# A change to a kernel

A Trainium2 kernel in Tile for eight cores. Each change is traced through the code before it is run; then its result is given, and at the end why.

## The inputs

From the reference program:

~~~python
D_MODEL = 1024
BATCH = 1
SEQ = 1024
DEPTH = 2
HEAD_DIM = 64
N_DIFF_HEADS = 6
DIFF_QK_DIM = HEAD_DIM // 2
N_GQA_HEADS = 6
N_GQA_KV_HEADS = 2
GQA_GROUP = N_GQA_HEADS // N_GQA_KV_HEADS
N_MEM_HEADS = 4
N_MEM = 256
GRID_W = 64
Q_BLOCK = 128
ROPE_THETA = 10000.0
NORM_EPS = 1e-6
DIFF_W = N_DIFF_HEADS * HEAD_DIM
GQA_W = N_GQA_HEADS * HEAD_DIM
GQA_KV_W = N_GQA_KV_HEADS * HEAD_DIM
MEM_W = N_MEM_HEADS * HEAD_DIM
D_MIX = DIFF_W + GQA_W + MEM_W
IN_SIZES = [DIFF_W, DIFF_W, DIFF_W, DIFF_W, GQA_W, GQA_KV_W, GQA_KV_W, GQA_W, MEM_W, MEM_W]
D_IN = sum(IN_SIZES)
IN_OFFSETS = [int(v) for v in np.cumsum(IN_SIZES)[:-1]]
kernel_name = "hybrid_diffattn_axialgqa_memxattn_encoder"
_drawn_inputs = setup_float32
def setup_float32(seed: int = 0) -> dict:
    key = jax.random.key(0)
    ks = jax.random.split(key, 14)
    f32 = jnp.float32
    n = jax.random.normal
    return {
        "x": n(ks[0], (BATCH, SEQ, D_MODEL), f32),
        "mem": n(ks[1], (BATCH, N_MEM, D_MODEL), f32),
        "pre_norm": 1.0 + 0.02 * n(ks[2], (DEPTH, D_MODEL), f32),
        "w_in": n(ks[3], (DEPTH, D_MODEL, D_IN), f32) * D_MODEL ** -0.5,
        "diff_lambda": 0.1 * n(ks[4], (DEPTH, 4, DIFF_QK_DIM), f32),
        "diff_subln": 1.0 + 0.02 * n(ks[5], (DEPTH, HEAD_DIM), f32),
        "gqa_q_norm": 1.0 + 0.02 * n(ks[6], (DEPTH, HEAD_DIM), f32),
        "gqa_k_norm": 1.0 + 0.02 * n(ks[7], (DEPTH, HEAD_DIM), f32),
        "mem_norm": 1.0 + 0.02 * n(ks[8], (DEPTH, D_MODEL), f32),
        "w_mem_kv": n(ks[9], (DEPTH, D_MODEL, 2 * MEM_W), f32) * D_MODEL ** -0.5,
        "w_out": n(ks[10], (DEPTH, D_MIX, D_MODEL), f32) * D_MIX ** -0.5,
        "post_norm": 1.0 + 0.02 * n(ks[11], (DEPTH, D_MODEL), f32),
    }
def setup_float32(seed=0):
    import zlib
    import numpy as np
    out = dict(_drawn_inputs(seed))
    spreads = {}
    factors = {'gqa_q_norm': 8.0,
     'gqa_k_norm': 8.0,
     'mem_norm': 8.0,
     'diff_lambda': 4.883,
     'diff_subln': 8.0}
    for name, (base, spread) in spreads.items():
        noise = np.random.default_rng([zlib.crc32(name.encode()), seed]).standard_normal(out[name].shape)
        drawn = base * np.exp(spread * noise) if base else spread * noise
        out[name] = __import__('jax').numpy.asarray(drawn.astype(out[name].dtype))
    for name, factor in factors.items():
        out[name] = (out[name] * factor).astype(out[name].dtype)
    return out
def setup_inputs():
    return {k: jnp.asarray(v).astype(jnp.bfloat16) for k, v in setup_float32(0).items()}
~~~

## The kernel

This version passes the check below.

~~~python
import math
from contextlib import ExitStack
import numpy as np
import concourse.bass as bass
from concourse import mybir
F32 = mybir.dt.float32
BF = mybir.dt.bfloat16
FP16 = mybir.dt.float16
AF = mybir.ActivationFunctionType
ALU = mybir.AluOpType
AX = mybir.AxisListType
GROUPS = [list(range(8))]
EPS = 1e-6
DW = 384 + 390
GW = 256 + 130
MW = 260
BIG, TINY = 1e30, 1e-20
def input_shard_spec():
    every = ("core_a", "core_b", "hbm")
    return {
        "x": (None, every, None),
        "mem_norm": ("core_a", None),
        "w_mem_kv": ("core_a", None, ("core_b", "hbm")),
    }
def _tables():
    t = np.arange(1024)
    inv = 10000.0 ** (-np.arange(0, 32, 2, dtype=np.float64) / 32)
    def cs(pos):
        a = pos[:, None] * inv[None, :]
        return np.cos(a), np.sin(a)
    lc, ls = cs(t)
    rc, rs = cs(t // 64)
    cc, s_c = cs(t % 64)
    iskey = ((t // 128) % 4 < 2).astype(np.float64)[:, None]
    out = np.concatenate([lc, lc, -ls, ls, rc, rc, cc, cc, -rs, rs, -s_c, s_c, iskey, 1.0 - iskey], axis=1)
    return np.ascontiguousarray(out.astype(np.float32))
def kernel(tc, ins, outs):
    nc = tc.nc
    out = outs[0]
    V, S, P, T = nc.vector, nc.scalar, nc.gpsimd, nc.tensor
    def bc(ap, axis, n):
        a = ap.unsqueeze(axis)
        shape = list(a.shape)
        shape[axis] = n
        return a.to_broadcast(shape)
    table = nc.inline_tensor(_tables(), name="rope_table")
    eyes = nc.inline_tensor(np.eye(128, dtype=np.float16), name="eye_table")
    with ExitStack() as es:
        cp = es.enter_context(tc.sbuf_pool(name="consts", bufs=1))
        wp = es.enter_context(tc.sbuf_pool(name="weights", bufs=1))
        sb = es.enter_context(tc.sbuf_pool(name="work", bufs=2))
        pp = es.enter_context(tc.psum_pool(name="psum", bufs=1))
        ET = mybir.EngineType
        es.enter_context(tc.manual_schedule(engines={ET.PE, ET.Activation, ET.DVE, ET.SP}))
        def ps_s(dt=F32):
            return pp.tile([128, 512 if dt == F32 else 1024], dt, tag="s", bufs=3, name="ps_s")
        def ps_st():
            return pp.tile([128, 2, 512], F32, tag="st", bufs=2, name="ps_st")
        def ps_pv():
            return pp.tile([128, 512], F32, tag="pv", bufs=1, name="ps_pv")
        x0 = cp.tile([128, 1024], BF, name="x0")
        nc.sync.dma_start(out=x0[:], in_=ins["x"][0, :, :])
        ident = cp.tile([128, 128], FP16, name="ident")
        nc.scalar.dma_start(out=ident[:], in_=eyes[:, :])
        gpre_r = cp.tile([16, 128], BF, name="gpre_r")
        nc.scalar.dma_start(out=gpre_r[:], in_=ins["pre_norm"][:, :].rearrange("l (k p) -> (l k) p", p=128))
        pid = nc.gpsimd.partition_id()
        rope = cp.tile([128, 194], F32, name="rope")
        P.dma_start(out=rope[:], in_=table[bass.ds(pid * 128, 128), :])
        srcs = [ins["w_in"][l, :, :].rearrange("(k p) c -> p k c", p=128) for l in range(2)]
        cols = {
            "dk": (384, 768),
            "dv": (768, 1152),
            "dq": (0, 384),
            "g": (1920, 2176),
            "gq": (1536, 1920),
            "m": (2560, 3072),
            "dg": (1152, 1536),
            "gg": (2176, 2560),
        }
        def load_w(l, nm):
            lo, hi = cols[nm]
            t = wp.tile([128, 8, hi - lo], BF, tag="w" + nm, name="w" + nm)
            nc.sync.dma_start(out=t[:], in_=srcs[l][:, :, lo:hi])
            ws[l][nm] = t
        def load_wout(l):
            t = wp.tile([128, 8, 1024], BF, tag="wout", name="wout")
            nc.sync.dma_start(out=t[:], in_=ins["w_out"][l, :, :].rearrange("(k p) c -> p k c", p=128))
            wout.append(t)
        ws = [{}, {}]
        wout = []
        for nm in ("dk", "dv", "dq"):
            load_w(0, nm)
        gmem_r = cp.tile([8, 128], BF, name="gmem_r")
        nc.scalar.dma_start(out=gmem_r[:], in_=ins["mem_norm"][0, :].rearrange("(k p) -> k p", p=128))
        gkn = cp.tile([128, 2, 64], BF, name="gkn")
        nc.scalar.dma_start(out=gkn[:], in_=ins["gqa_k_norm"][:, :].partition_broadcast(128))
        gqn = cp.tile([128, 2, 64], BF, name="gqn")
        nc.scalar.dma_start(out=gqn[:], in_=ins["gqa_q_norm"][:, :].partition_broadcast(128))
        sln = cp.tile([128, 2, 64], BF, name="sln")
        nc.scalar.dma_start(out=sln[:], in_=ins["diff_subln"][:, :].partition_broadcast(128))
        dlm = cp.tile([128, 2, 4, 32], BF, name="dlm")
        nc.scalar.dma_start(out=dlm[:], in_=ins["diff_lambda"][:, :, :].partition_broadcast(128))
        load_w(0, "g")
        memt = cp.tile([128, 2, 1024], BF, name="memt")
        nc.sync.dma_start(out=memt[:], in_=ins["mem"][0, :, :].rearrange("(t p) d -> p t d", p=128))
        wmem = cp.tile([128, 8, 128], BF, name="wmem")
        gpost = cp.tile([128, 2, 1024], BF, name="gpost")
        gate_scr = cp.tile([1, 4], FP16, name="gate_scr")
        def hold_loads(src):
            nc.sync.dma_start(out=gate_scr[0:1, 0:2], in_=src)
        mhalf = cp.tile([128, 8], F32, name="mhalf")
        P.memset(mhalf[:], -0.5)
        pd_ = cp.tile([128, DW], FP16, name="pd_")
        pg_ = cp.tile([128, GW], FP16, name="pg_")
        P.memset(pd_[:, 384:], 1.0)
        qbd = cp.tile([128, 3, 4, 128], FP16, name="qbd")
        V.memset(qbd[:], 0.0)
        identb = cp.tile([128, 128], BF, name="identb")
        V.tensor_copy(identb[:], ident[:])
        def rsqrt(ss, n, scale, tag):
            a = sb.tile([128, n], F32, tag=tag + "a", name=tag + "a")
            P.tensor_scalar(a[:], ss, scale, EPS, ALU.mult, ALU.add)
            r = sb.tile([128, n], F32, tag=tag + "r", name=tag + "r")
            P.tensor_tensor(r[:], a[:], mhalf[:, :n], ALU.pow)
            return r
        gT = cp.tile([128, 16], F32, name="gT")
        pt = ps_s(BF)
        T.transpose(pt[:, :16], gpre_r[:], identb[:16, :16])
        V.tensor_copy(gT[:], pt[:, :16])
        lcos = cp.tile([128, 32], FP16, name="lcos")
        lsin = cp.tile([128, 32], FP16, name="lsin")
        acos = rope[:, 64:128]
        asin = rope[:, 128:192]
        ident32 = cp.tile([128, 128], F32, name="ident32")
        ones16 = cp.tile([128, 128], FP16, name="ones16")
        ones32 = cp.tile([1, 128], F32, name="ones32")
        qg = cp.tile([128, 6, 128], FP16, name="qg")
        qm = cp.tile([128, 2, 2, 128], FP16, name="qm")
        pm = cp.tile([128, MW], FP16, name="pm")
        vm = cp.tile([128, MW], FP16, name="vm")
        subg = cp.tile([128, 2, 64], F32, name="subg")
        neglam = cp.tile([128, 2], F32, name="neglam")
        def axial_tables(g, l, scale, nm):
            c = cp.tile([128, 64], FP16, name=f"c_{nm}{l}")
            s = cp.tile([128, 64], FP16, name=f"s_{nm}{l}")
            gf = cp.tile([128, 64], F32, name=f"g_{nm}{l}")
            P.tensor_scalar(gf[:], g[:, l, :], scale, 0.0, ALU.mult, ALU.add)
            P.tensor_tensor(c[:], acos, gf[:], ALU.mult)
            s4 = s[:].rearrange("p (b t d) -> p b t d", b=2, t=2)
            a4 = asin.rearrange("p (b t d) -> p b t d", b=2, t=2)
            g4 = gf[:].rearrange("p (b t d) -> p b t d", b=2, t=2)
            P.tensor_tensor(s4[:, :, 0, :], a4[:, :, 0, :], g4[:, :, 1, :], ALU.mult)
            P.tensor_tensor(s4[:, :, 1, :], a4[:, :, 1, :], g4[:, :, 0, :], ALU.mult)
            return c, s
        big = cp.tile([128, 8 * (DW + GW)], FP16, name="big")
        dall = big[:, 0 : 8 * DW].rearrange("p (r f) -> p r f", r=8)
        gall = big[:, 8 * DW :].rearrange("p (r f) -> p r f", r=8)
        mall = cp.tile([128, 8, MW], FP16, name="mall")
        junk = cp.tile([128, 1024], FP16, name="junk")
        def gather(dst, src):
            with tc.collective(replica_groups=GROUPS, shared_outs=[dst], sems=1) as c:
                inc = c.remote_dma_broadcast_einops(dst, src, remote_sem=c.sems[0], repeat="R p f -> S p R f")
                c.wait_inc(c.sems[0], inc, acquire=[dst])
        def proj(hT, w):
            p = ps_s()
            n = w.shape[2]
            for k in range(8):
                T.matmul(p[:, 0:n], lhsT=hT[:, k, :], rhs=w[:, k, :], start=(k == 0), stop=(k == 7))
            return p
        def rope_lin(xs, nb, o):
            x4 = xs.rearrange("p (b t d) -> p b t d", b=nb, t=2)
            t1 = sb.tile([128, nb, 32], FP16, tag="r1", name="r1")
            t2 = sb.tile([128, nb, 2, 16], FP16, tag="r2", name="r2")
            V.tensor_tensor(t1[:], xs.rearrange("p (b d) -> p b d", b=nb), bc(lcos[:], 1, nb), ALU.mult)
            V.tensor_tensor(t2[:, :, 0, :], x4[:, :, 1, :], bc(lsin[:, 0:16], 1, nb), ALU.mult)
            V.tensor_tensor(t2[:, :, 1, :], x4[:, :, 0, :], bc(lsin[:, 16:32], 1, nb), ALU.mult)
            V.tensor_tensor(o, t1[:].rearrange("p b d -> p (b d)"), t2[:].rearrange("p b t d -> p (b t d)"), ALU.add)
        def rope_axial_a(xs, nh, tab, tag):
            c, s = tab
            sq = sb.tile([128, nh, 64], F32, tag="sq", name="sq")
            x3 = xs.rearrange("p (h d) -> p h d", h=nh)
            V.tensor_tensor(sq[:], x3, x3, ALU.mult)
            ss = sb.tile([128, nh], F32, tag="hss", name="hss")
            V.tensor_reduce(ss[:], sq[:], AX.X, ALU.add)
            r = rsqrt(ss[:], nh, 1.0 / 64, "h" + tag)
            t1 = sb.tile([128, nh, 64], FP16, tag="r1", name="r1")
            t2 = sb.tile([128, nh, 2, 2, 16], FP16, tag="r2", name="r2")
            x5 = xs.rearrange("p (h b t d) -> p h b t d", h=nh, b=2, t=2)
            s4 = s[:].rearrange("p (b t d) -> p b t d", b=2, t=2)
            V.tensor_tensor(t1[:], x3, bc(c[:], 1, nh), ALU.mult)
            for t in range(2):
                V.tensor_tensor(t2[:, :, :, t, :], x5[:, :, :, 1 - t, :], bc(s4[:, :, t, :], 1, nh), ALU.mult)
            t3 = sb.tile([128, nh, 64], FP16, tag="r3", name="r3")
            V.tensor_tensor(t3[:], t1[:], t2[:].rearrange("p h b t d -> p h (b t d)"), ALU.add)
            return t3, r
        def rope_axial_b(tr, o):
            V.tensor_tensor(o, tr[0][:], bc(tr[1][:], 2, 64), ALU.mult)
        def flip(src, cuts, dt=FP16):
            p = ps_s(dt)
            for i, (lo, hi) in enumerate(cuts):
                T.transpose(p[0 : hi - lo, i * 128 : (i + 1) * 128], src[:, lo:hi], ident[:])
            return p
        G128 = [(i * 128, (i + 1) * 128) for i in range(4)]
        G64 = [(i * 64, (i + 1) * 64) for i in range(6)]
        hm = cp.tile([128, 2, 8, 128], FP16, name="hm")
        gM = cp.tile([128, 8], F32, name="gM")
        mn = cp.tile([128, 2, 1024], FP16, name="mn")
        def mem_norms():
            ss = cp.tile([128, 2], F32, name="mss")
            for t in range(2):
                S.activation(junk[:], memt[:, t, :], AF.Square, accum_out=ss[:, t : t + 1])
            r = rsqrt(ss[:], 2, 1.0 / 1024, "mr")
            pt = ps_s(BF)
            T.transpose(pt[:, :8], gmem_r[:], identb[:8, :8])
            V.tensor_copy(gM[:], pt[:, :8])
            for t in range(2):
                V.tensor_scalar(mn[:, t, :], memt[:, t, :], r[:, t : t + 1], None, ALU.mult)
        def mem_flip(t, half):
            p = flip(mn[:, t, half * 512 : half * 512 + 512], G128)
            V.tensor_tensor(
                hm[:, t, half * 4 : half * 4 + 4, :],
                p[:, 0:512].rearrange("p (k t) -> p k t", k=4),
                bc(gM[:, 4 * half : 4 + 4 * half], 2, 128),
                ALU.mult,
            )
        def mem_proj():
            p = ps_s()
            for t in range(2):
                for k in range(8):
                    T.matmul(
                        p[:, t * 128 : (t + 1) * 128],
                        lhsT=hm[:, t, k, :],
                        rhs=wmem[:, k, :],
                        start=(k == 0),
                        stop=(k == 7),
                    )
            S.copy(
                vm[:].rearrange("p (g d) -> p g d", g=4)[:, :, 0:64],
                p[:, 0:256].rearrange("p (g d) -> p g d", g=4),
            )
            P.tensor_scalar(pm[:], vm[:], rope[:, 193:194], 0.0, ALU.mult, ALU.add)
            pk = ps_s()
            for k in range(8):
                T.matmul(pk[:, 0:256], lhsT=wmem[:, k, :], rhs=hm[:, :, k, :], start=(k == 0), stop=(k == 7))
            V.scalar_tensor_tensor(pm[:, 0:256], pk[:, 0:256], rope[:, 192:193], pm[:, 0:256], ALU.mult, ALU.add)
            gather(mall[:], pm[:])
        class Layer:
            pass
        def begin(L, l, xt, idt, dt):
            L.l, L.xt = l, xt
            L.w = ws[l]
            ss = sb.tile([128, 1], F32, tag="ss", name="ss")
            S.activation(junk[:], xt[:], AF.Square, accum_out=ss[:])
            L.hT = sb.tile([128, 8, 128], FP16, tag="hT", bufs=1, name="hT")
            for half in range(2):
                p = ps_s(dt)
                for j in range(4):
                    k = half * 4 + j
                    T.transpose(p[:, j * 128 : (j + 1) * 128], xt[:, k * 128 : (k + 1) * 128], idt[:])
                V.tensor_tensor(
                    L.hT[:, half * 4 : half * 4 + 4, :],
                    p[:, 0:512].rearrange("p (k t) -> p k t", k=4),
                    bc(gT[:, 8 * l + 4 * half : 8 * l + 4 * half + 4], 2, 128),
                    ALU.mult,
                )
            L.rstd = rsqrt(ss[:], 1, 1.0 / 1024, "rx")
            L.half_r = sb.tile([128, 1], F32, tag="half_r", name="half_r")
            P.tensor_scalar(L.half_r[:], L.rstd[:], 0.5, 0.0, ALU.mult, ALU.add)
            L.raw = sb.tile([128, 1024], FP16, tag="raw", bufs=1, name="raw")
            L.th = sb.tile([128, 1024], FP16, tag="th", bufs=1, name="th")
            L.gate = sb.tile([128, 1024], FP16, tag="gate", bufs=1, name="gate")
            L.mixed = sb.tile([128, 1024], FP16, tag="mixed", bufs=1, name="mixed")
            L.od = sb.tile([128, 12, 65], F32, tag="od", bufs=1, name="od")
        def diff_kv_1(L):
            p = proj(L.hT, L.w["dk"])
            xdk = sb.tile([128, 384], FP16, tag="xdk", name="xdk")
            S.activation(xdk[:], p[:, 0:384], AF.Copy, scale=L.rstd[:])
            L.kd = sb.tile([128, 384], FP16, tag="kd", name="kd")
            rope_lin(xdk[:], 12, L.kd[:])
        def diff_kv_2(L):
            p = proj(L.hT, L.w["dv"])
            S.activation(
                pd_[:, 384:].rearrange("p (h d) -> p h d", h=6)[:, :, 0:64],
                p[:, 0:384].rearrange("p (h d) -> p h d", h=6),
                AF.Copy,
                scale=L.rstd[:],
            )
        def diff_kv_3(L):
            p = flip(L.kd, G128[:3])
            V.tensor_copy(pd_[:, 0:384], p[:, 0:384])
            gather(dall, pd_[:])
        def diff_q_1(L):
            p = proj(L.hT, L.w["dq"])
            xdq = sb.tile([128, 384], FP16, tag="xdk", name="xdq")
            S.activation(xdq[:], p[:, 0:384], AF.Copy, scale=L.rstd[:])
            L.qd = sb.tile([128, 384], FP16, tag="kd", name="qd")
            rope_lin(xdq[:], 12, L.qd[:])
        def diff_q_2(L):
            p = flip(L.qd, G128[:3])
            for j in range(4):
                (V.tensor_copy if j % 2 else S.copy)(
                    qbd[32 * j : 32 * j + 32, :, j, :],
                    p[32 * j : 32 * j + 32, 0:384].rearrange("p (g q) -> p g q", g=3),
                )
        def gqa_kv_1(L):
            p = proj(L.hT, L.w["g"])
            xk = sb.tile([128, 128], FP16, tag="xk", name="xk")
            S.activation(xk[:], p[:, 0:128], AF.Copy, scale=L.rstd[:])
            S.activation(
                pg_[:, 256:].rearrange("p (h d) -> p h d", h=2)[:, :, 0:64],
                p[:, 128:256].rearrange("p (h d) -> p h d", h=2),
                AF.Copy,
                scale=L.rstd[:],
            )
            L.kg = sb.tile([128, 128], FP16, tag="kg", name="kg")
            L.kr = rope_axial_a(xk[:], 2, tabs[L.l][1], "k")
        def gqa_kv_2(L):
            rope_axial_b(L.kr, L.kg[:].rearrange("p (h d) -> p h d", h=2))
        def gqa_kv_3(L):
            p = flip(L.kg, G64[:2])
            V.tensor_copy(pg_[0:64, 0:256], p[0:64, 0:256])
            gather(gall, pg_[:])
        def gqa_q_1(L):
            p = proj(L.hT, L.w["gq"])
            xgq = sb.tile([128, 384], FP16, tag="xgq", name="xgq")
            S.activation(xgq[:], p[:, 0:384], AF.Copy, scale=L.rstd[:])
            L.gq = sb.tile([128, 384], FP16, tag="gq", name="gq")
            L.qr = rope_axial_a(xgq[:], 6, tabs[L.l][0], "q")
        def gqa_q_2(L):
            rope_axial_b(L.qr, L.gq[:].rearrange("p (h d) -> p h d", h=6))
        def gqa_q_3(L):
            p = flip(L.gq, G64)
            V.tensor_copy(qg[0:64, :, :], p[0:64, 0:768].rearrange("p (h q) -> p h q", h=6))
        def gating(L, p, lo, hi):
            S.activation(L.th[:, lo:hi], p, AF.Tanh, scale=L.half_r[:])
            V.tensor_scalar(L.raw[:, lo:hi], p, L.half_r[:], None, ALU.mult)
            V.scalar_tensor_tensor(L.gate[:, lo:hi], L.th[:, lo:hi], 1.0, L.raw[:, lo:hi], ALU.add, ALU.mult)
        def mem_q_1(L):
            p = proj(L.hT, L.w["m"])
            L.xmq = sb.tile([128, 256], FP16, tag="xmq", name="xmq")
            S.activation(L.xmq[:], p[:, 0:256], AF.Copy, scale=L.rstd[:])
            gating(L, p[:, 256:512], 768, 1024)
        def mem_q_2(L):
            p = flip(L.xmq, G128[:2])
            for j in range(2):
                V.tensor_copy(
                    qm[64 * j : 64 * j + 64, :, j, :],
                    p[64 * j : 64 * j + 64, 0:256].rearrange("p (h q) -> p h q", h=2),
                )
        def diff_gate(L):
            p = proj(L.hT, L.w["dg"])
            gating(L, p[:, 0:384], 0, 384)
            g6 = L.gate[:, 0:384].rearrange("p (h d) -> p h d", h=6)
            P.tensor_tensor(g6, g6, bc(subg[:, L.l, :], 1, 6), ALU.mult)
        def gqa_gate(L):
            p = proj(L.hT, L.w["gg"])
            gating(L, p[:, 0:384], 384, 768)
        def values(po, pe, kt2, n, v):
            for u in range(2):
                kt = 2 * kt2 + u
                for j in range(n):
                    T.matmul(
                        po[:, j * 65 : (j + 1) * 65],
                        lhsT=pe[:, u, j * 128 : (j + 1) * 128],
                        rhs=v(kt, j),
                        start=(kt == 0 and j == 0),
                        stop=(kt == 7 and j == n - 1),
                        skip_group_check=True,
                    )
        def diff_values(g):
            return lambda kt, j: dall[:, kt, 384 + (2 * g + j // 2) * 65 : 384 + (2 * g + j // 2) * 65 + 65]
        def diff_attention(L, groups, filler):
            steps = [(g, kt2) for g in groups for kt2 in range(4)]
            pes, pos = {}, {}
            def scores(g, kt2):
                st = ps_st()
                for u in range(2):
                    T.matmul(
                        st[:, u, :],
                        lhsT=dall[:, 2 * kt2 + u, g * 128 : (g + 1) * 128],
                        rhs=qbd[:, g, :, :],
                        start=True,
                        stop=True,
                    )
                pe = sb.tile([128, 2, 512], BF, tag="pe", bufs=4, name="pe")
                S.activation(pe[:], st[:], AF.Exp, scale=32.0**-0.5)
                pes[g, kt2] = pe
            scores(*steps[0])
            for i, (g, kt2) in enumerate(steps):
                if i + 1 < len(steps):
                    scores(*steps[i + 1])
                if filler:
                    filler.pop(0)()
                if kt2 == 0:
                    pos[g] = ps_pv()
                values(pos[g], pes[g, kt2], kt2, 4, diff_values(g))
                if kt2 == 3:
                    V.tensor_copy(
                        L.od[:, 4 * g : 4 * g + 4, :], pos[g][:, 0:260].rearrange("p (j d) -> p j d", j=4)
                    )
        def diff_finish(L):
            rd = sb.tile([128, 12], F32, tag="rd", bufs=1, name="rd")
            V.reciprocal(rd[:], L.od[:, :, 64])
            L.rd = rd
            rl = sb.tile([128, 6], F32, tag="rl", bufs=1, name="rl")
            r2 = rd[:].rearrange("p (h t) -> p h t", t=2)
            V.tensor_scalar(rl[:], r2[:, :, 1], neglam[:, L.l : L.l + 1], None, ALU.mult)
            o5 = L.od[:].rearrange("p (h t) d -> p h t d", t=2)
            d1 = sb.tile([128, 6, 64], F32, tag="d1", bufs=1, name="d1")
            d2 = sb.tile([128, 6, 64], F32, tag="d2", bufs=1, name="d2")
            V.tensor_tensor(d1[:], o5[:, :, 0, 0:64], bc(r2[:, :, 0], 2, 64), ALU.mult)
            P.tensor_tensor(d2[:], o5[:, :, 1, 0:64], bc(rl[:], 2, 64), ALU.mult)
            V.tensor_tensor(d1[:], d1[:], d2[:], ALU.add)
            V.tensor_tensor(d2[:], d1[:], d1[:], ALU.mult)
            ssd = sb.tile([128, 6], F32, tag="ssd", bufs=1, name="ssd")
            V.tensor_reduce(ssd[:], d2[:], AX.X, ALU.add)
            rr = rsqrt(ssd[:], 6, 1.0 / 64, "d")
            g6 = L.gate[:, 0:384].rearrange("p (h d) -> p h d", h=6)
            V.tensor_tensor(d1[:], d1[:], g6, ALU.mult)
            V.tensor_tensor(
                L.mixed[:, 0:384].rearrange("p (h d) -> p h d", h=6), d1[:], bc(rr[:], 2, 64), ALU.mult
            )
        def diff_check(L):
            ext = sb.tile([128, 2], F32, tag="ext", name="ext")
            V.tensor_reduce(ext[:, 0:1], L.od[:, :, 64], AX.X, ALU.max)
            V.tensor_reduce(ext[:, 1:2], L.rd[:], AX.X, ALU.max)
            bad16 = sb.tile([128, 2], FP16, tag="bad16", name="bad16")
            V.tensor_scalar(bad16[:, 0:1], ext[:, 0:1], BIG, None, ALU.is_gt)
            V.tensor_scalar(bad16[:, 1:2], ext[:, 1:2], 1.0 / TINY, None, ALU.is_gt)
            p = ps_s()
            T.matmul(p[0:1, 0:2], lhsT=ones16[:, 0:1], rhs=bad16[:], start=True, stop=True)
            badf = sb.tile([1, 1], F32, tag="badf", name="badf")
            V.tensor_reduce(badf[:], p[0:1, 0:2], AX.X, ALU.add)
            L.badi = sb.tile([1, 1], mybir.dt.int32, tag="badi", name="badi")
            V.tensor_copy(L.badi[:], badf[:])
        def diff_exact(L):
            for g in range(3):
                mx = sb.tile([128, 4, 2], F32, tag="mxf", bufs=1, name="mxf")
                for j in range(4):
                    for hf in range(2):
                        p = ps_s()
                        T.matmul(
                            p[:],
                            lhsT=qbd[:, g, j, :],
                            rhs=dall[:, 4 * hf : 4 * hf + 4, g * 128 : (g + 1) * 128],
                            start=True,
                            stop=True,
                        )
                        V.tensor_reduce(mx[:, j, hf : hf + 1], p[:], AX.X, ALU.max)
                nmf = sb.tile([128, 4], F32, tag="nmf", bufs=1, name="nmf")
                V.tensor_reduce(nmf[:], mx[:], AX.X, ALU.max, negate=True)
                p = ps_s()
                for j in range(4):
                    T.matmul(
                        p[0:1, j * 128 : (j + 1) * 128], lhsT=nmf[:, j : j + 1], rhs=ident32[:], start=True, stop=True
                    )
                nrf = sb.tile([1, 512], F32, tag="nrf", bufs=1, name="nrf")
                S.copy(nrf[:], p[0:1, :])
                po = ps_pv()
                for kt2 in range(4):
                    st = ps_st()
                    for u in range(2):
                        T.matmul(
                            st[:, u, :], lhsT=ones32[:], rhs=nrf[:], start=True, stop=False, skip_group_check=True
                        )
                        T.matmul(
                            st[:, u, :],
                            lhsT=dall[:, 2 * kt2 + u, g * 128 : (g + 1) * 128],
                            rhs=qbd[:, g, :, :],
                            start=False,
                            stop=True,
                            skip_group_check=True,
                        )
                    pe = sb.tile([128, 2, 512], BF, tag="pe", bufs=4, name="pe")
                    S.activation(pe[:], st[:], AF.Exp, scale=32.0**-0.5)
                    values(po, pe, kt2, 4, diff_values(g))
                V.tensor_copy(L.od[:, 4 * g : 4 * g + 4, :], po[:, 0:260].rearrange("p (j d) -> p j d", j=4))
            diff_finish(L)
        def mem_max(L):
            L.nmm = sb.tile([128, 4], FP16, tag="nmm", name="nmm")
            for hp in range(2):
                p = ps_s()
                for j in range(2):
                    T.matmul(
                        p[:, j * 256 : (j + 1) * 256],
                        lhsT=qm[:, hp, j, :],
                        rhs=mall[:, 4 * L.l + hp, 0:256],
                        start=True,
                        stop=True,
                    )
                V.tensor_reduce(
                    L.nmm[:, 2 * hp : 2 * hp + 2], p[:].rearrange("p (h m) -> p h m", h=2), AX.X, ALU.max, negate=True
                )
        def mem_row(L):
            p = ps_s()
            for h in range(4):
                T.matmul(
                    p[0:1, h * 128 : (h + 1) * 128], lhsT=L.nmm[:, h : h + 1], rhs=ident[:], start=True, stop=True
                )
            L.nrow = sb.tile([1, 512], FP16, tag="nrow", name="nrow")
            S.copy(L.nrow[:], p[0:1, :])
        def mem_scores(L):
            st = ps_st()
            for t in range(2):
                T.matmul(st[:, t, :], lhsT=ones16[0:1, :], rhs=L.nrow[:], start=True, stop=False, skip_group_check=True)
                for hp in range(2):
                    T.matmul(
                        st[:, t, hp * 256 : (hp + 1) * 256],
                        lhsT=mall[:, 4 * L.l + hp, t * 128 : (t + 1) * 128],
                        rhs=qm[:, hp, :, :],
                        start=False,
                        stop=True,
                        skip_group_check=True,
                    )
            L.pem = sb.tile([128, 2, 512], FP16, tag="pem", bufs=1, name="pem")
            S.activation(L.pem[:], st[:], AF.Exp, scale=0.125)
        def mem_values(L):
            po = ps_pv()
            for h in range(4):
                for t in range(2):
                    c0 = t * 130 + (h % 2) * 65
                    T.matmul(
                        po[:, h * 65 : (h + 1) * 65],
                        lhsT=L.pem[:, t, h * 128 : (h + 1) * 128],
                        rhs=mall[:, 4 * L.l + 2 + h // 2, c0 : c0 + 65],
                        start=(t == 0),
                        stop=(t == 1),
                    )
            o4 = po[:, 0:260].rearrange("p (h d) -> p h d", h=4)
            rc = sb.tile([128, 4], F32, tag="rc", name="rc")
            V.reciprocal(rc[:], o4[:, :, 64])
            on = sb.tile([128, 4, 64], FP16, tag="on", name="on")
            V.tensor_tensor(on[:], o4[:, :, 0:64], bc(rc[:], 2, 64), ALU.mult)
            P.tensor_tensor(
                L.mixed[:, 768:1024], on[:].rearrange("p h d -> p (h d)"), L.gate[:, 768:1024], ALU.mult
            )
        def gqa_max_steps(L):
            L.mx = [sb.tile([128, 3, 2], F32, tag=f"mx{kv}", name=f"mx{kv}") for kv in range(2)]
            L.nm = [sb.tile([128, 3], FP16, tag=f"nm{kv}", name=f"nm{kv}") for kv in range(2)]
            def step(kv, j, hf):
                def f():
                    p = ps_s()
                    T.matmul(
                        p[:],
                        lhsT=qg[0:64, 3 * kv + j, :],
                        rhs=gall[0:64, 4 * hf : 4 * hf + 4, kv * 128 : (kv + 1) * 128],
                        start=True,
                        stop=True,
                    )
                    V.tensor_reduce(L.mx[kv][:, j, hf : hf + 1], p[:], AX.X, ALU.max)
                    if j == 2 and hf == 1:
                        V.tensor_reduce(L.nm[kv][:], L.mx[kv][:], AX.X, ALU.max, negate=True)
                return f
            return [step(kv, j, hf) for kv in range(2) for j in range(3) for hf in range(2)]
        def gqa_row(L, kv):
            p = ps_s()
            for j in range(3):
                T.matmul(
                    p[64:65, j * 128 : (j + 1) * 128], lhsT=L.nm[kv][:, j : j + 1], rhs=ident[:], start=True, stop=True
                )
            S.copy(qg[64:65, 3 * kv : 3 * kv + 3, :], p[64:65, 0:384].rearrange("p (n q) -> p n q", n=3))
        def gqa_attention(L, filler):
            steps = [(kv, kt2) for kv in range(2) for kt2 in range(4)]
            pes, pos = {}, {}
            def scores(kv, kt2):
                st = ps_st()
                for u in range(2):
                    T.matmul(
                        st[:, u, 0:384],
                        lhsT=gall[:, 2 * kt2 + u, kv * 128 : (kv + 1) * 128],
                        rhs=qg[:, 3 * kv : 3 * kv + 3, :],
                        start=True,
                        stop=True,
                    )
                pe = sb.tile([128, 2, 384], FP16, tag="pe", bufs=4, name="pe")
                S.activation(pe[:], st[:, :, 0:384], AF.Exp)
                pes[kv, kt2] = pe
            scores(*steps[0])
            for i, (kv, kt2) in enumerate(steps):
                if i + 1 < len(steps):
                    scores(*steps[i + 1])
                if filler:
                    filler.pop(0)()
                if kt2 == 0:
                    pos[kv] = ps_pv()
                values(
                    pos[kv], pes[kv, kt2], kt2, 3, lambda kt, j: gall[:, kt, 256 + kv * 65 : 256 + kv * 65 + 65]
                )
                if kt2 == 3:
                    o3 = pos[kv][:, 0:195].rearrange("p (h d) -> p h d", h=3)
                    rg = sb.tile([128, 3], F32, tag="rg", name="rg")
                    V.reciprocal(rg[:], o3[:, :, 64])
                    for j in range(3):
                        c0 = 384 + (3 * kv + j) * 64
                        V.scalar_tensor_tensor(
                            L.mixed[:, c0 : c0 + 64],
                            o3[:, j, 0:64],
                            rg[:, j : j + 1],
                            L.gate[:, c0 : c0 + 64],
                            ALU.mult,
                            ALU.mult,
                        )
        def fallback(L):
            _, (bad,) = nc.values_load_multi_w_load_instructions(
                L.badi[0:1, 0:1], engines=[ET.PE, ET.Activation, ET.DVE, ET.Pool, ET.SP], min_val=0, max_val=256
            )
            with tc.If(bad > 0, preferred_fallthrough_block=False):
                diff_exact(L)
        def out_proj(L):
            l = L.l
            mT = sb.tile([128, 8, 128], FP16, tag="mT", bufs=1, name="mT")
            order = [6, 7, 0, 1, 2, 3, 4, 5]
            def turn(q):
                p = flip(L.mixed, [(k * 128, (k + 1) * 128) for k in order[4 * q : 4 * q + 4]])
                for i, eng in ((0, S.copy), (1, V.tensor_copy)):
                    eng(
                        mT[:, 4 * q + 2 * i : 4 * q + 2 * i + 2, :],
                        p[:, 256 * i : 256 * i + 256].rearrange("p (k t) -> p k t", k=2),
                    )
            yps = ps_st()
            def mm(hf, lo, hi):
                for i in range(lo, hi):
                    T.matmul(
                        yps[:, hf, :],
                        lhsT=mT[:, i, :],
                        rhs=wout[l][:, order[i], hf * 512 : (hf + 1) * 512],
                        start=(i == 0),
                        stop=(i == 7),
                        skip_group_check=True,
                    )
            turn(0)
            turn(1)
            sy = sb.tile([128, 2], F32, tag="sy", name="sy")
            yg = sb.tile([128, 1024], F32, tag="yg", bufs=1, name="yg")
            def half(hf):
                cs = slice(hf * 512, (hf + 1) * 512)
                S.activation(junk[:, 0:512], yps[:, hf, :], AF.Square, accum_out=sy[:, hf : hf + 1])
                V.tensor_tensor(yg[:, cs], yps[:, hf, :], gpost[:, l, cs], ALU.mult)
            mm(0, 0, 8)
            half(0)
            mm(1, 0, 8)
            half(1)
            sy1 = sb.tile([128, 1], F32, tag="sy1", name="sy1")
            P.tensor_tensor(sy1[:], sy[:, 0:1], sy[:, 1:2], ALU.add)
            ry = rsqrt(sy1[:], 1, 1.0 / 1024, "ry")
            xn = sb.tile([128, 1024], FP16 if l == 0 else BF, tag=f"xn{l}", bufs=1, name=f"xn{l}")
            npc = 2 if l == 0 else 4
            wd = 1024 // npc
            for q in range(npc):
                cs = slice(q * wd, (q + 1) * wd)
                V.scalar_tensor_tensor(xn[:, cs], yg[:, cs], ry[:], L.xt[:, cs], ALU.mult, ALU.add)
            L.xn = xn
        A = Layer()
        begin(A, 0, x0, identb, BF)
        V.tensor_copy(lcos[:], rope[:, 0:32])
        V.tensor_copy(lsin[:], rope[:, 32:64])
        P.memset(pg_[:], 1.0)
        P.memset(vm[:], 1.0)
        tabs = [[None, axial_tables(gkn, 0, 1.0, "k")], [None, None]]
        diff_kv_1(A)
        diff_kv_2(A)
        diff_kv_3(A)
        hold_loads(pd_[0:1, 0:2])
        nc.sync.dma_start(out=wmem[:], in_=ins["w_mem_kv"][0, :, :].rearrange("(k p) c -> p k c", p=128))
        for nm in ("gq", "m", "dg", "gg"):
            load_w(0, nm)
        load_wout(0)
        nc.sync.dma_start(out=gpost[:], in_=ins["post_norm"][:, :].partition_broadcast(128))
        diff_q_1(A)
        gqa_kv_1(A)
        diff_q_2(A)
        gqa_kv_2(A)
        gqa_kv_3(A)
        V.memset(ones16[:], 1.0)
        V.memset(qg[:], 0.0)
        V.memset(qm[:], 0.0)
        mem_norms()
        for t in range(2):
            for half in range(2):
                mem_flip(t, half)
        tabs[0][0] = axial_tables(gqn, 0, 0.125, "q")
        P.memset(ones32[:], 1.0)
        P.tensor_copy(ident32[:], ident[:])
        lprod = cp.tile([128, 2, 2, 32], F32, name="lprod")
        P.tensor_tensor(lprod[:], dlm[:, :, 0::2, :], dlm[:, :, 1::2, :], ALU.mult)
        lsum = cp.tile([128, 4], F32, name="lsum")
        V.tensor_reduce(lsum[:], lprod[:].rearrange("p a b c -> p (a b) c"), AX.X, ALU.add)
        lexp = cp.tile([128, 4], F32, name="lexp")
        S.activation(lexp[:], lsum[:], AF.Exp)
        for l in range(2):
            li = 0.8 - 0.6 * math.exp(-0.3 * l)
            P.tensor_scalar(subg[:, l, :], sln[:, l, :], 1.0 - li, 0.0, ALU.mult, ALU.add)
            P.tensor_tensor(
                neglam[:, l : l + 1], lexp[:, 2 * l + 1 : 2 * l + 2], lexp[:, 2 * l : 2 * l + 1], ALU.subtract
            )
            P.tensor_scalar(neglam[:, l : l + 1], neglam[:, l : l + 1], -li, 0.0, ALU.add, ALU.add)
        mem_proj()
        diff_attention(A, [0], [])
        gqa_q_1(A)
        mem_q_1(A)
        gqa_q_2(A)
        diff_attention(A, [1], [])
        gqa_q_3(A)
        mem_q_2(A)
        steps = gqa_max_steps(A)
        diff_gate(A)
        gqa_gate(A)
        diff_attention(A, [2], steps)
        while steps:
            steps.pop(0)()
        tabs[1] = [axial_tables(gqn, 1, 0.125, "q"), axial_tables(gkn, 1, 1.0, "k")]
        gqa_row(A, 0)
        diff_finish(A)
        gqa_row(A, 1)
        fill = [
            lambda: diff_check(A),
            lambda: mem_max(A),
            lambda: mem_row(A),
        ]
        for nm in ("dk", "dv", "dq", "g", "gq", "m", "dg", "gg"):
            load_w(1, nm)
        gqa_attention(A, fill)
        mem_scores(A)
        mem_values(A)
        fallback(A)
        out_proj(A)
        load_wout(1)
        B = Layer()
        begin(B, 1, A.xn, ident, FP16)
        diff_kv_1(B)
        diff_kv_2(B)
        diff_kv_3(B)
        diff_q_1(B)
        gqa_kv_1(B)
        diff_q_2(B)
        mem_q_1(B)
        gqa_kv_2(B)
        gqa_kv_3(B)
        gqa_q_1(B)
        mem_q_2(B)
        mem_max(B)
        diff_gate(B)
        gqa_q_2(B)
        mem_row(B)
        gqa_gate(B)
        gqa_q_3(B)
        mem_scores(B)
        mem_values(B)
        steps = gqa_max_steps(B)
        diff_attention(B, [0, 1, 2], steps)
        while steps:
            steps.pop(0)()
        gqa_row(B, 0)
        gqa_row(B, 1)
        diff_finish(B)
        gqa_attention(B, [lambda: diff_check(B)])
        fallback(B)
        out_proj(B)
        xt = B.xn
        pieces = [big[:, q * 2048 : (q + 1) * 2048].bitcast(BF).rearrange("p (r f) -> p r f", r=8) for q in range(4)]
        ov = out[0, :, :].rearrange("(r p) d -> p r d", p=128)
        with tc.collective(replica_groups=GROUPS, shared_outs=pieces, sems=4) as c:
            incs = [
                c.remote_dma_broadcast_einops(
                    pieces[q], xt[:, q * 256 : (q + 1) * 256], remote_sem=c.sems[q], repeat="R p f -> S p R f"
                )
                for q in range(4)
            ]
            for q in range(4):
                c.wait_inc(c.sems[q], incs[q], acquire=[pieces[q]])
        for q in range(4):
            nc.sync.dma_start(out=ov[:, :, q * 256 : (q + 1) * 256], in_=pieces[q])
~~~

## The check

Each version is built for the chip and then run in the instruction-level simulator with its race detector on. The run must end, and the outputs must be finite and agree with the reference within bounds. A version can fail by a data race, a semaphore race, a deadlock, NaN or inf, wrong values, a read of memory that it has not written, or a refusal by the build. The simulator fills memory that was never written with NaN and refuses most reads of bytes that still belong to an earlier tile. Tile gives a tile its slot at its first write; tiles of one tag take their slots in the order in which the code first writes them, while other ready work may be reordered; a deadlock over slots is found when the kernel is built.

## Change 1, to the kernel above

~~~diff
--- before.py
+++ after.py
@@ -106,9 +106,13 @@
         nc.sync.dma_start(out=memt[:], in_=ins["mem"][0, :, :].rearrange("(t p) d -> p t d", p=128))
         wmem = cp.tile([128, 8, 128], BF, name="wmem")
         gpost = cp.tile([128, 2, 1024], BF, name="gpost")
-        gate_scr = cp.tile([1, 4], FP16, name="gate_scr")
+        holds = []
+        gate_scr = cp.tile([1, 64], FP16, name="gate_scr")
         def hold_loads(src):
-            nc.sync.dma_start(out=gate_scr[0:1, 0:2], in_=src)
+            i = 2 * len(holds)
+            if src.dtype != FP16:
+                src = src.bitcast(FP16)
+            holds.append(nc.sync.dma_start(out=gate_scr[0:1, i : i + 2], in_=src))
         mhalf = cp.tile([128, 8], F32, name="mhalf")
         P.memset(mhalf[:], -0.5)
         pd_ = cp.tile([128, DW], FP16, name="pd_")
@@ -158,10 +162,23 @@
         gall = big[:, 8 * DW :].rearrange("p (r f) -> p r f", r=8)
         mall = cp.tile([128, 8, MW], FP16, name="mall")
         junk = cp.tile([128, 1024], FP16, name="junk")
-        def gather(dst, src):
-            with tc.collective(replica_groups=GROUPS, shared_outs=[dst], sems=1) as c:
-                inc = c.remote_dma_broadcast_einops(dst, src, remote_sem=c.sems[0], repeat="R p f -> S p R f")
-                c.wait_inc(c.sems[0], inc, acquire=[dst])
+        fin = cp.tile([128, 4, 8, 256], BF, name="fin")
+        class Exchange:
+            def __init__(self, dsts):
+                self.stack = ExitStack()
+                self.dsts = dsts
+                self.c = self.stack.enter_context(
+                    tc.collective(replica_groups=GROUPS, shared_outs=dsts, sems=len(dsts))
+                )
+                self.incs = [None] * len(dsts)
+            def send(self, i, src):
+                self.incs[i] = self.c.remote_dma_broadcast_einops(
+                    self.dsts[i], src, remote_sem=self.c.sems[i], repeat="R p f -> S p R f"
+                )
+            def wait(self, i):
+                self.c.wait_inc(self.c.sems[i], self.incs[i], acquire=[self.dsts[i]])
+            def close(self):
+                self.stack.close()
         def proj(hT, w):
             p = ps_s()
             n = w.shape[2]
@@ -244,7 +261,7 @@
             for k in range(8):
                 T.matmul(pk[:, 0:256], lhsT=wmem[:, k, :], rhs=hm[:, :, k, :], start=(k == 0), stop=(k == 7))
             V.scalar_tensor_tensor(pm[:, 0:256], pk[:, 0:256], rope[:, 192:193], pm[:, 0:256], ALU.mult, ALU.add)
-            gather(mall[:], pm[:])
+            A.x.send(2, pm[:])
         class Layer:
             pass
         def begin(L, l, xt, idt, dt):
@@ -289,7 +306,7 @@
         def diff_kv_3(L):
             p = flip(L.kd, G128[:3])
             V.tensor_copy(pd_[:, 0:384], p[:, 0:384])
-            gather(dall, pd_[:])
+            L.x.send(0, pd_[:])
         def diff_q_1(L):
             p = proj(L.hT, L.w["dq"])
             xdq = sb.tile([128, 384], FP16, tag="xdk", name="xdq")
@@ -320,7 +337,7 @@
         def gqa_kv_3(L):
             p = flip(L.kg, G64[:2])
             V.tensor_copy(pg_[0:64, 0:256], p[0:64, 0:256])
-            gather(gall, pg_[:])
+            L.x.send(1, pg_[:])
         def gqa_q_1(L):
             p = proj(L.hT, L.w["gq"])
             xgq = sb.tile([128, 384], FP16, tag="xgq", name="xgq")
@@ -516,7 +533,7 @@
             L.pem = sb.tile([128, 2, 512], FP16, tag="pem", bufs=1, name="pem")
             S.activation(L.pem[:], st[:], AF.Exp, scale=0.125)
         def mem_values(L):
-            po = ps_pv()
+            po = ps_s()
             for h in range(4):
                 for t in range(2):
                     c0 = t * 130 + (h % 2) * 65
@@ -618,11 +635,11 @@
                         mT[:, 4 * q + 2 * i : 4 * q + 2 * i + 2, :],
                         p[:, 256 * i : 256 * i + 256].rearrange("p (k t) -> p k t", k=2),
                     )
-            yps = ps_st()
+            yps = [ps_s(), ps_s()]
             def mm(hf, lo, hi):
                 for i in range(lo, hi):
                     T.matmul(
-                        yps[:, hf, :],
+                        yps[hf][:],
                         lhsT=mT[:, i, :],
                         rhs=wout[l][:, order[i], hf * 512 : (hf + 1) * 512],
                         start=(i == 0),
@@ -635,8 +652,8 @@
             yg = sb.tile([128, 1024], F32, tag="yg", bufs=1, name="yg")
             def half(hf):
                 cs = slice(hf * 512, (hf + 1) * 512)
-                S.activation(junk[:, 0:512], yps[:, hf, :], AF.Square, accum_out=sy[:, hf : hf + 1])
-                V.tensor_tensor(yg[:, cs], yps[:, hf, :], gpost[:, l, cs], ALU.mult)
+                S.activation(junk[:, 0:512], yps[hf][:], AF.Square, accum_out=sy[:, hf : hf + 1])
+                V.tensor_tensor(yg[:, cs], yps[hf][:], gpost[:, l, cs], ALU.mult)
             mm(0, 0, 8)
             half(0)
             mm(1, 0, 8)
@@ -652,6 +669,7 @@
                 V.scalar_tensor_tensor(xn[:, cs], yg[:, cs], ry[:], L.xt[:, cs], ALU.mult, ALU.add)
             L.xn = xn
         A = Layer()
+        A.x = Exchange([dall, gall, mall[:]])
         begin(A, 0, x0, identb, BF)
         V.tensor_copy(lcos[:], rope[:, 0:32])
         V.tensor_copy(lsin[:], rope[:, 32:64])
@@ -663,70 +681,90 @@
         diff_kv_3(A)
         hold_loads(pd_[0:1, 0:2])
         nc.sync.dma_start(out=wmem[:], in_=ins["w_mem_kv"][0, :, :].rearrange("(k p) c -> p k c", p=128))
-        for nm in ("gq", "m", "dg", "gg"):
-            load_w(0, nm)
-        load_wout(0)
-        nc.sync.dma_start(out=gpost[:], in_=ins["post_norm"][:, :].partition_broadcast(128))
         diff_q_1(A)
         gqa_kv_1(A)
         diff_q_2(A)
         gqa_kv_2(A)
         gqa_kv_3(A)
+        hold_loads(pg_[0:1, 0:2])
+        load_w(0, "gq")
+        load_w(0, "m")
+        hold_loads(ws[0]["gq"][0:1, 0, 0:2])
+        load_w(0, "dg")
+        hold_loads(ws[0]["m"][0:1, 0, 0:2])
+        load_w(0, "gg")
+        hold_loads(ws[0]["dg"][0:1, 0, 0:2])
+        load_wout(0)
+        hold_loads(ws[0]["gg"][0:1, 0, 0:2])
+        nc.sync.dma_start(out=gpost[:], in_=ins["post_norm"][:, :].partition_broadcast(128))
         V.memset(ones16[:], 1.0)
+        mem_norms()
         V.memset(qg[:], 0.0)
         V.memset(qm[:], 0.0)
-        mem_norms()
-        for t in range(2):
-            for half in range(2):
-                mem_flip(t, half)
         tabs[0][0] = axial_tables(gqn, 0, 0.125, "q")
         P.memset(ones32[:], 1.0)
         P.tensor_copy(ident32[:], ident[:])
         lprod = cp.tile([128, 2, 2, 32], F32, name="lprod")
         P.tensor_tensor(lprod[:], dlm[:, :, 0::2, :], dlm[:, :, 1::2, :], ALU.mult)
         lsum = cp.tile([128, 4], F32, name="lsum")
-        V.tensor_reduce(lsum[:], lprod[:].rearrange("p a b c -> p (a b) c"), AX.X, ALU.add)
         lexp = cp.tile([128, 4], F32, name="lexp")
-        S.activation(lexp[:], lsum[:], AF.Exp)
-        for l in range(2):
-            li = 0.8 - 0.6 * math.exp(-0.3 * l)
-            P.tensor_scalar(subg[:, l, :], sln[:, l, :], 1.0 - li, 0.0, ALU.mult, ALU.add)
-            P.tensor_tensor(
-                neglam[:, l : l + 1], lexp[:, 2 * l + 1 : 2 * l + 2], lexp[:, 2 * l : 2 * l + 1], ALU.subtract
-            )
-            P.tensor_scalar(neglam[:, l : l + 1], neglam[:, l : l + 1], -li, 0.0, ALU.add, ALU.add)
-        mem_proj()
-        diff_attention(A, [0], [])
-        gqa_q_1(A)
-        mem_q_1(A)
-        gqa_q_2(A)
-        diff_attention(A, [1], [])
-        gqa_q_3(A)
-        mem_q_2(A)
+        def lambdas():
+            V.tensor_reduce(lsum[:], lprod[:].rearrange("p a b c -> p (a b) c"), AX.X, ALU.add)
+            S.activation(lexp[:], lsum[:], AF.Exp)
+            for l in range(2):
+                li = 0.8 - 0.6 * math.exp(-0.3 * l)
+                P.tensor_scalar(subg[:, l, :], sln[:, l, :], 1.0 - li, 0.0, ALU.mult, ALU.add)
+                P.tensor_tensor(
+                    neglam[:, l : l + 1], lexp[:, 2 * l + 1 : 2 * l + 2], lexp[:, 2 * l : 2 * l + 1], ALU.subtract
+                )
+                P.tensor_scalar(neglam[:, l : l + 1], neglam[:, l : l + 1], -li, 0.0, ALU.add, ALU.add)
+        mem_flip(0, 0)
+        mem_flip(0, 1)
+        A.x.wait(0)
         steps = gqa_max_steps(A)
-        diff_gate(A)
-        gqa_gate(A)
-        diff_attention(A, [2], steps)
-        while steps:
-            steps.pop(0)()
+        diff_attention(
+            A,
+            [0, 1, 2],
+            [
+                lambda: mem_flip(1, 0),
+                lambda: mem_flip(1, 1),
+                lambda: mem_proj(),
+                lambda: lambdas(),
+                lambda: gqa_q_1(A),
+                lambda: mem_q_1(A),
+                lambda: gqa_q_2(A),
+                lambda: (gqa_q_3(A), A.x.wait(1)),
+                lambda: (mem_q_2(A), steps.pop(0)()),
+                lambda: (steps.pop(0)(), steps.pop(0)()),
+                lambda: (diff_gate(A), steps.pop(0)()),
+                lambda: (gqa_gate(A), steps.pop(0)(), steps.pop(0)()),
+            ],
+        )
+        gqa_row(A, 0)
         tabs[1] = [axial_tables(gqn, 1, 0.125, "q"), axial_tables(gkn, 1, 1.0, "k")]
-        gqa_row(A, 0)
-        diff_finish(A)
-        gqa_row(A, 1)
-        fill = [
-            lambda: diff_check(A),
-            lambda: mem_max(A),
-            lambda: mem_row(A),
-        ]
         for nm in ("dk", "dv", "dq", "g", "gq", "m", "dg", "gg"):
             load_w(1, nm)
-        gqa_attention(A, fill)
-        mem_scores(A)
-        mem_values(A)
+        A.x.wait(2)
+        gqa_attention(
+            A,
+            [
+                lambda: (steps.pop(0)(), steps.pop(0)(), steps.pop(0)()),
+                lambda: (steps.pop(0)(), steps.pop(0)(), steps.pop(0)()),
+                lambda: gqa_row(A, 1),
+                lambda: mem_max(A),
+                lambda: mem_row(A),
+                lambda: mem_scores(A),
+                lambda: diff_finish(A),
+                lambda: mem_values(A),
+            ],
+        )
+        diff_check(A)
+        A.x.close()
         fallback(A)
         out_proj(A)
         load_wout(1)
         B = Layer()
+        B.x = Exchange([dall, gall] + [fin[:, q, :, :] for q in range(4)])
         begin(B, 1, A.xn, ident, FP16)
         diff_kv_1(B)
         diff_kv_2(B)
@@ -748,9 +786,9 @@
         mem_scores(B)
         mem_values(B)
         steps = gqa_max_steps(B)
-        diff_attention(B, [0, 1, 2], steps)
-        while steps:
-            steps.pop(0)()
+        B.x.wait(0)
+        B.x.wait(1)
+        diff_attention(B, [0, 1, 2], [steps.pop(0) for _ in range(12)])
         gqa_row(B, 0)
         gqa_row(B, 1)
         diff_finish(B)
@@ -758,16 +796,11 @@
         fallback(B)
         out_proj(B)
         xt = B.xn
-        pieces = [big[:, q * 2048 : (q + 1) * 2048].bitcast(BF).rearrange("p (r f) -> p r f", r=8) for q in range(4)]
         ov = out[0, :, :].rearrange("(r p) d -> p r d", p=128)
-        with tc.collective(replica_groups=GROUPS, shared_outs=pieces, sems=4) as c:
-            incs = [
-                c.remote_dma_broadcast_einops(
-                    pieces[q], xt[:, q * 256 : (q + 1) * 256], remote_sem=c.sems[q], repeat="R p f -> S p R f"
-                )
-                for q in range(4)
-            ]
-            for q in range(4):
-                c.wait_inc(c.sems[q], incs[q], acquire=[pieces[q]])
         for q in range(4):
-            nc.sync.dma_start(out=ov[:, :, q * 256 : (q + 1) * 256], in_=pieces[q])
+            B.x.send(2 + q, xt[:, q * 256 : (q + 1) * 256])
+        for q in range(4):
+            B.x.wait(2 + q)
+        B.x.close()
+        for q in range(4):
+            nc.sync.dma_start(out=ov[:, :, q * 256 : (q + 1) * 256], in_=fin[:, q, :, :])
~~~

### Trace

1. The hunks in order.
 - `hold_loads`: `gate_scr` grows to 64 columns, and each hold takes its own two.
 - `gather` becomes `Exchange`, an open collective with one semaphore per destination; `fin` is new.
 - `mem_proj`, `diff_kv_3` and `gqa_kv_3` send on semaphores 2, 0 and 1.
 - `mem_values` moves from tag `pv` to tag `s`; `yps` moves from one `st` tile to two `s` tiles.
 - `A.x` opens before `begin(A, ...)`; the loads gain holds.
 - Layer A's work becomes fillers; `A.x.close()` precedes `fallback(A)`.
 - `B.x` has six destinations; the final exchange goes to `fin`, with `fallback(B)` inside the open collective.

2. Holds: six calls run (`pd_`, `pg_`, `gq`, `m`, `dg`, `gg`), so i = 0, 2, ..., 10 and the last writes columns 10:12 of 64. The weight sources are BF, bitcast to FP16 at equal width, shape [1,2]. Can SP block on itself? The `pg_` hold needs `gqa_kv_3`, which needs weight `g`, loaded earlier on SP. The `gq` hold follows `load_w(0, "gq")`. Every hold waits for something already issued, so no cycle forms.

3. Space: `fin` is 4*8*256*2 = 16384 bytes per partition. Constants come to about 78.7 KB with it, weights to 3072*16 + 16384 = 65536, and work tags to about 59.9 KB (`pe` 8192, four 2048 gate tiles, `yg` 4096, `od` 3120, and so on). The total is near 204100 bytes. The Trainium skill's SBUF page gives about 208 KiB usable, 212992 bytes, so roughly 8.5 KiB is left.

4. PSUM: tag `s` holds 3 banks, `st` 2*2, `pv` 1, giving 8, unchanged. In `out_proj`, `yps = [ps_s(), ps_s()]` precedes the flips, but slots come at first write: flip 0, flip 1, yps[0], yps[1]. The fourth needs flip 0's slot, released by the copies `eng(mT...)` of `turn(0)`, which precede `mm`. No slot deadlock. `half(0)` reads only yps[0] while `mm(1, ...)` writes another bank; the ScalarE and VectorE reads of one bank are dependencies that Tile serializes.

5. `mem_values` is now a filler at i = 7 of `gqa_attention`, while `pos[1]` holds the only `pv` slot. With `po = ps_s()` it needs no `pv` slot. Its h and t loops finish each start/stop pair before the next begins, so clearing the bank's bits loses no unfinished sum.

6. Layer A filler counts. `diff_attention(A, [0, 1, 2], ...)` has 3*4 = 12 steps and twelve fillers. Max steps popped: filler 9 takes 1, 10 takes 2, 11 takes 1, 12 takes 2, six in all: exactly kv = 0, whose last one writes `L.nm[0]`. Then `gqa_row(A, 0)`. In `gqa_attention`, i = 0 and 1 take three each, finishing kv = 1, and i = 2 runs `gqa_row(A, 1)`. The first kv = 1 scores are emitted at i = 3 through `scores(*steps[i + 1])`, before that trip's filler but after i = 2. The row 64 of heads 3..5 is therefore written first.
 The local `steps` in the attention functions shadows the outer list; the lambdas use the outer one, which B rebinds only afterwards.

7. Producers before consumers. Fillers 1 and 2 finish `hm` before `mem_proj` at 3. `lambdas` at 4 writes `subg` before `diff_gate` at 11, and `neglam` before `diff_finish`. `gqa_q_1` at 5 uses `tabs[0][0]`, set earlier; `gqa_q_3` at 8 fills `qg` before the first max step at 9. `mem_q_2` at 9 fills `qm` before `mem_max`. `mem_max`, `mem_row`, `mem_scores` and `mem_values` run at i = 3, 4, 5, 7. `L.rd` exists from i = 6 before `diff_check`. Memsets of `ones16`, `qg` and `qm` precede all uses. No unwritten read arises.

8. Can fillers jam the in-order engines? At i = 5 PE issues scores 6 into one `st` slot, then `mem_scores` into the slot of scores 5. That slot is freed by the exp of 5, already earlier on ScalarE than the later exps. Projection and flip tiles in `s` are evacuated by instructions emitted before the next tile. The wait runs forward in each queue.

9. Receives: `A.x.wait(0)` precedes the first `dall` read, wait(1) at filler 8 precedes the first `gall` read at 9, and wait(2) precedes `mem_max` and follows the send in filler 3. Each wait(i) follows its own send(i) in code, and all cores run the same order, so no wait can precede the send its peers need. Separate semaphores keep increments for the three destinations apart. Does a peer's layer-B send overwrite `dall` still read in A? `B.x` is a new collective over the same `shared_outs`, entered after `fallback(A)` and `out_proj(A)`, so its entry comes after all those reads. The inside of the handshake is left out of the printed lines.

10. Layer B: wait(0) and wait(1) stand before `diff_attention(B, ...)`; the list of popped steps has 12 entries for 12 steps. Earlier `mem_max(B)` and `mem_values(B)` read `mall`, acquired in A and not in `B.x`. `pd_` and `pg_` rewrites in B come after `A.x.close()`, and their reads by A's sends are recorded accesses.

11. Final exchange: incs 2..5 are sent from quarter columns of `xn1` (BF) to `fin[:, q, :, :]`, shape [128, 8, 256], BF, matching the old pieces. `wait(2 + q)` for all four and the close precede the stores. `fin` has no earlier reader, and the move removes the overlap with `big`.

12. Does `fallback(B)`, a `tc.If`, break the open `B.x`? Its body reads `dall`, acquired by wait(0), and neither sends nor waits on B's semaphores; sends 2..5 come after it on every path. `load_w` and `load_wout` also sit outside it. Whether the builder accepts a conditional within an open collective is not shown; nothing printed forbids it.

13. Weighing: the counts, slots, bytes and first writes all close. The riskiest access is the remote write into `dall` for layer B while slow cores may still read it; the new collective entered after `out_proj(A)` closes it. The conditional inside `B.x` remains the open risk. The forecast is a pass.

Verdict before the run: it passes the check (chance of passing: 73 in 100).

### Result

The version passed the check.

## Why change 1 passed

A near version deadlocked:

~~~text
concourse.bass_interp.DeadlockException: Deadlock detected!
Tile ps_pv_873 (needed by I-874, InstMatmult from kernel.py::540) is waiting for a slot of tag 'pv' of pool 'psum' (bufs=1); all of that tag's slots are held by ps_pv_817.
If the tiles on a line above must be live at the same time, raise bufs= for their tag or give some of them another tag.
Core 0, ins I-875, InstMatmult from kernel.py::540 deadlocked waiting for instruction I-874, InstMatmult from kernel.py::540 to start in instruction I-875
Core 0, ins I-876, InstMatmult from kernel.py::540 deadlocked waiting for instruction I-875, InstMatmult from kernel.py::540 to start in instruction I-876
[cut]
~~~

From that version to this one:

~~~diff
--- before.py
+++ after.py
@@ -534,5 +534,5 @@
             S.activation(L.pem[:], st[:], AF.Exp, scale=0.125)
         def mem_values(L):
-            po = ps_pv()
+            po = ps_s()
             for h in range(4):
                 for t in range(2):
@@ -746,17 +746,12 @@
             load_w(1, nm)
         A.x.wait(2)
-        def gqa_fill(L):
-            return [
-                lambda: (steps.pop(0)(), steps.pop(0)()),
-                lambda: (steps.pop(0)(), steps.pop(0)()),
-                lambda: (steps.pop(0)(), steps.pop(0)()),
-                lambda: gqa_row(L, 1),
-            ]
         gqa_attention(
             A,
-            gqa_fill(A)[:3]
-            + [
+            [
+                lambda: (steps.pop(0)(), steps.pop(0)(), steps.pop(0)()),
+                lambda: (steps.pop(0)(), steps.pop(0)(), steps.pop(0)()),
+                lambda: gqa_row(A, 1),
                 lambda: mem_max(A),
-                lambda: (gqa_row(A, 1), mem_row(A)),
+                lambda: mem_row(A),
                 lambda: mem_scores(A),
                 lambda: diff_finish(A),
~~~

The place most easily broken is `mem_values(A)`, the filler at i = 7 of `gqa_attention`. There kv = 1, kt2 = 3, and `pos[1]`, first written at i = 4, is still open. Its last `values` call follows that filler in the code, and its reads by `V.reciprocal(rg[:], ...)` and `V.scalar_tensor_tensor` come later still. Tag `pv` has `bufs=1`, and PE stands in the `manual_schedule` engines, so the code's order holds there.

With `po = ps_pv()`, the first matmul of `mem_values` would need the slot of `pos[1]`, while the matmuls that let `pos[1]` finish stand behind it. The near version's message says this: `ps_pv_873`, needed by I-874, waits for a slot of tag `pv`, held by `ps_pv_817`. Counted from the diff's line 534, line 540 is the `T.matmul` of `mem_values`, so `ps_pv_873` is its `po`. The only earlier `pv` tile with accesses still to come at that point is `pos[1]`, so `ps_pv_817` is `pos[1]`. I-875 and I-876, matmuls of the same source line, queue behind I-874.

`po = ps_s()` removes the request. Tag `s` has three slots, and each earlier tile's evacuation is written before the next tile needs its slot. Tile releases a tile's slot only after all of its accessors, and the message shows the request waiting on such a holder.

The near version also ran `gqa_row(A, 1)` at i = 4, after `scores(1, 0)` and `scores(1, 1)` were written; the effect of that was not run.

The trace in hindsight. Step 5 decided it: it placed `mem_values` at i = 7 and saw that "`pos[1]` holds the only `pv` slot", which is exactly the near version's deadlock. Step 6 also closed the place of `gqa_row(A, 1)`: i = 2, with the first kv = 1 scores at i = 3. One detail of step 9 is loose: `B.x` shares only `dall` and `gall` with `A.x`, omits `mall` and adds four slices of `fin`; its argument about `dall` does not need more. Step 9 rested on the handshake inside the collective, which is not printed, and step 12 on the builder accepting a conditional in an open collective; the pass settles both for this check, and says nothing of the chip.

To carry over. When work is moved into a filler list inside a loop that holds an accumulator tile, check each filler's tiles against the tags live at that trip: a request for a one-slot tag whose holder is finished by later instructions on the same engine deadlocks where `manual_schedule` holds that engine to the code's order.
